# A change to a kernel

A Trainium2 kernel in raw Bass. Each change is traced through the code before it is run; then its result is given, and at the end why.

## The inputs

From the reference program:

~~~python
D_MODEL = 1024
BATCH = 1
SEQ = 256
DEPTH = 4
DEC_BATCH = 8
DEC_SEQ = 1
PAST_LEN = 1024
PAGE_SIZE = 128
N_MIXERS = 3
N_A = (DEPTH + 2) // 3
N_B = (DEPTH + 1) // 3
N_C = DEPTH // 3
EPS = 1e-6
F32 = jnp.float32
M_DINNER = 2 * D_MODEL
M_HEADDIM = 64
M_HEADS = M_DINNER // M_HEADDIM
M_GROUPS = 4
M_DSTATE = 128
M_CONV = 4
M_GN = M_GROUPS * M_DSTATE
M_CONV_DIM = M_DINNER + 2 * M_GN
M_PROJ = M_DINNER + M_CONV_DIM + M_HEADS
M_CHUNK = 128
N_HEADS = 16
HEAD_DIM = D_MODEL // N_HEADS
KV_HEADS = 4
HPG = N_HEADS // KV_HEADS
KV_DIM = KV_HEADS * HEAD_DIM
CMP_BLOCK = 32
CMP_STRIDE = 16
SEL_BLOCK = 64
SEL_TOPK = 16
WINDOW = 512
SEL_QBLK = 32
WIN_QBLK = 128
NSA_PROJ = N_HEADS * HEAD_DIM + 6 * KV_DIM + 3 * N_HEADS
SCALE = HEAD_DIM ** -0.5
REL_BUCKETS = 32
REL_MAX_DIST = 128
H_DK = 128
H_HEADS = D_MODEL // H_DK
H_DV = D_MODEL // H_HEADS
H_CHUNK = 32
MOE_GROUPS = 4
MOE_EPG = 4
MOE_EXPERTS = MOE_GROUPS * MOE_EPG
MOE_TOPK = 2
MOE_FF = 512
~~~

The reference program's inputs, by name, type and shape:

~~~text
x_prompt: float32 [1, 256, 1024]
x_sample: float32 [8, 1, 1024]
state_ssm: float32 [2, 8, 32, 64, 128]
state_conv: float32 [2, 8, 3, 3072]
cache_kv_cmp: float32 [1, 80, 128, 2, 4, 64]
cache_kv_sel: float32 [1, 80, 128, 2, 4, 64]
cache_kv_win: float32 [1, 8, 512, 2, 4, 64]
state_hgrn: float32 [1, 8, 8, 128, 128]
page_table: int32 [8, 8]
norm_g: float32 [4, 2, 1024]
rel_table: float32 [32, 16]
m_w_in: float32 [2, 1024, 5152]
m_conv_w: float32 [2, 4, 3072]
m_conv_b: float32 [2, 3072]
m_dt_bias: float32 [2, 32]
m_a_log: float32 [2, 32]
m_d: float32 [2, 32]
m_norm_g: float32 [2, 2048]
m_w_out: float32 [2, 2048, 1024]
n_w_in: float32 [1, 1024, 2608]
n_q_g: float32 [1, 64]
n_k_g: float32 [1, 3, 64]
n_cmp_pe: float32 [1, 2, 32, 64]
n_cmp_w1: float32 [1, 2, 2048, 64]
n_cmp_w2: float32 [1, 2, 64, 64]
n_w_out: float32 [1, 1024, 1024]
h_w_in: float32 [1, 1024, 4096]
h_lb: float32 [4, 1024]
h_norm_g: float32 [1, 128]
h_w_out: float32 [1, 1024, 1024]
moe_w_rg: float32 [4, 1024, 4]
moe_b_rg: float32 [4, 4]
moe_w_re: float32 [4, 1024, 16]
moe_b_re: float32 [4, 16]
moe_w1: float32 [4, 16, 1024, 512]
moe_w3: float32 [4, 16, 1024, 512]
moe_w2: float32 [4, 16, 512, 1024]
~~~

## The kernel

This version passes the check below. Parts that the changes do not touch are left out, as marked.

~~~python
import math
from contextlib import ExitStack, contextmanager
import numpy as np
import concourse.bass as bass
from concourse import mybir
ALU = mybir.AluOpType
ACT = mybir.ActivationFunctionType
AX = mybir.AxisListType
F32 = mybir.dt.float32
I32 = mybir.dt.int32
U32 = mybir.dt.uint32
D = 1024
LP = 256
NB = 8
T = LP + NB
KT = D // 128
# ... lines 17 to 20 left out
NCH = 24
# ... lines 22 to 32 left out
HC = 32
NHC = LP // HC
HBS = 4
# ... lines 36 to 41 stand in the diff
LATE = 10
QUEUE = SLOTS + LATE
PARTS_OF_PAIR = 12
FILLS = PARTS_OF_PAIR * NE // 2 // QUEUE
SLOT = 2048
EK = D // 128
# ... lines 48 to 53 left out
def constants():
# ... lines 55 to 80 left out
    c["slot_no"] = np.tile(np.arange(2 * CAP) - UNTAKEN * 1.0, (128, 1))
# ... lines 82 to 88 left out
    off, at = {}, 0
# ... lines 90 to 110 left out
class Count:
# ... lines 112 to 114 left out
    def one(self):
        self.n += self.step
        return self.sem, self.step
    def of(self, i, per, k):
        return self.sem, i * (per * self.step) + (self.start + k * self.step)
    def now(self):
        return self.sem, self.turn + self.n
    def at(self, k):
        return self.sem, self.start + k * self.step
# ... lines 124 to 131 left out
class Core:
    def __init__(self, nc, ctx):
        self.nc, self.ctx, self.counts, self.blocks = nc, ctx, {}, 0
        self.owned, self.spare, self.made = {}, {}, 0
        self.bank = [ctx.enter_context(nc.psum_tensor(f"bank{i}", [128, 512], F32)) for i in range(8)]
    def sb(self, name, shape, dt=F32, ctx=None):
        return (ctx or self.ctx).enter_context(self.nc.sbuf_tensor(name, shape, dt))
    def count(self, name, step=1):
        if name not in self.counts:
            self.counts[name] = Count(self.ctx.enter_context(self.nc.semaphore(name)), step)
        return self.counts[name]
    @contextmanager
    def own(self):
        def count(name, step=1, soft=False):
            if name not in self.owned:
                spare = self.spare.setdefault((step, soft), [])
                if spare:
                    c = spare.pop()
                else:
                    c = Count(self.ctx.enter_context(self.nc.semaphore(f"own_{self.made}")), step)
                    self.made += 1
                c.start, c.soft = c.n, soft
                self.owned[name] = c
            return self.owned[name]
# ... lines 156 to 171 left out
        self.core = core
# ... lines 173 to 207 left out
def build(nc, I, O):
    with ExitStack() as ctx:
        core = Core(nc, ctx)
        sb, count, bank = core.sb, core.count, core.bank
# ... lines 212 to 214 left out
        xT = sb("xT", [128, KT, T])
# ... lines 216 to 221 left out
        def cst(name):
            a, n = coff[name]
            return consts[:, a:a + n]
# ... lines 225 to 227 left out
        ident, ones = cst("ident"), cst("ones")
# ... lines 229 to 267 left out
            def link(ins):
                ins.then_inc(*c.one())
                eng.wait_ge(*c.now())
                return ins
# ... lines 272 to 378 left out
def ssd_layer(env, count, j, layer):
    (nc, core, I, O, W, cst, par, xT, uT, eps, scratch, linker, ident, ones, w_dt) = (
        env[k] for k in ("nc", "core", "I", "O", "W", "cst", "par", "xT", "uT", "eps", "scratch", "linker", "ident", "ones", "w_dt"))
    bank = core.bank
# ... lines 383 to 390 left out
    conv_begun, dec_added, conv_silu = count("conv_begun"), count("dec_added"), count("conv_silu")
# ... lines 392 to 411 left out
    x_squared, x_sums, x_root, u_done = count("x_squared"), count("x_sums"), count("x_root"), count("u_done")
# ... lines 413 to 424 left out
    with ExitStack() as st:
        def sb(name, shape, dt=F32):
            return core.sb(n + name, shape, dt, st)
# ... lines 428 to 460 left out
        with core.block() as block:
# ... lines 462 to 728 left out
            def _(act):
# ... lines 730 to 748 left out
                def scale(i):
# ... lines 750 to 866 left out
            def _(dve):
                env["scale_u"](layer)
                link = linker(dve, dt_dve)
                def conv(p):
# ... lines 871 to 873 left out
                    for k in (2, 1, 0):
                        s = 3 - k
                        ins = nc.vector.scalar_tensor_tensor(out=o[:, s:LP], in0=ps[:, 0:LP - s], scalar=par("conv_w", (j * NCH + c) * 4 + k),
# ... lines 877 to 880 left out
                    ins.then_inc(*tile_taken.one())
                def conv_dec(g):
                    a = CI + 4 * g if g < 2 else 4 * (g - 2)
                    dve.wait_ge(*tile_taken.at(4 * g + 4))
                    nc.vector.tensor_tensor(xbc[:, a:a + 4, LP:T], xbc[:, a:a + 4, LP:T], pre[:, a:a + 4], ALU.add).then_inc(*dec_added.one())
# ... lines 886 to 902 left out
                def sum_y(i):
                    dve.wait_ge(*h_read.at(i + 1))
                    nc.vector.tensor_reduce(ys[:, i], tmp[:, i % 2], AX.X, ALU.add).then_inc(*tmp_read.one())
                def weigh(u):
# ... lines 907 to 911 left out
                    for out, r in ((xdt, 0), (xdd, 32)):
                        ins = nc.vector.tensor_tensor(out[:, u % 2].rearrange("p (h d) -> p h d", h=8), src,
                                                      nat[:, u % 2, r + 8 * g:r + 8 * g + 8].rearrange("p (h o) -> p h o", o=1).to_broadcast([128, 8, 64]),
                                                      ALU.mult)
                    ins.then_inc(*x_weighed.one())
# ... lines 917 to 1015 left out
                for t in range(KT):
# ... lines 1017 to 1019 left out
                    nc.vector.tensor_tensor(xT[:, t], xT[:, t], part[t % 2], ALU.add).then_inc(*out_added.one())
# ... lines 1021 to 1023 left out
def moe(env, layer):
    (nc, core, I, O, W, cst, par, xT, uT, eps, scratch, linker, ident, ones) = (
        env[k] for k in ("nc", "core", "I", "O", "W", "cst", "par", "xT", "uT", "eps", "scratch", "linker", "ident", "ones"))
    count, bank = core.count, core.bank
    pe_done, act_done, dve_done = (count(n) for n in ("pe_done", "act_done", "dve_done"))
    n = f"e{layer}_"
    TT = 3
    tok0 = (T - 128, 0, 128)
    PAIR = 2 * CAP
    PAIRS = NE // 2
    FOUR = 4
    with ExitStack() as st:
        def sb(name, shape, dt=F32):
            return core.sb(n + name, shape, dt, st)
# ... lines 1038 to 1044 left out
        comb = sb("comb", [128, TT, 16])
        taken = sb("taken", [128, TT + 1, NE])
        row = sb("row", [128, TT * NE])
        most = sb("most", [128, 1])
        crowded = sb("crowded", [1, 1], mybir.dt.int32)
        u_nat = sb("u_nat", [128, TT, EK, 128])
# ... lines 1051 to 1057 stand in the diff
        halves = tuple((t, h) for t in range(TT) for h in range(2))
        mark = {}
        first = W.used
# ... lines 1061 to 1073 left out
        def in_room(at, shape):
            size = math.prod(shape[1:])
            names = "abcd"[:len(shape) - 1]
            flat = room[0:shape[0], at:at + size]
            return flat.rearrange(f"p ({' '.join(names)}) -> p {' '.join(names)}", **dict(zip(names, shape[1:])))
# ... lines 1079 to 1083 left out
        pos, base = sb("pos", [128, 2, NE]), sb("base", [128, TT, NE])
        held = sb("held", [128, 2, NE])
        spot, jump, bound = (sb(name, [128, 2, PAIRS]) for name in ("spot", "jump", "bound"))
        slot, weight = sb("slot", [128, TT, PAIRS]), sb("weight", [128, TT, PAIRS])
        from_prompt, from_last = sb("from_prompt", [128, 2, CAP]), sb("from_last", [128, 2, CAP], I32)
        xg = in_room(648, [128, EK, PAIR])
        sg = in_room(1672, [PAIR, FF])
# ... lines 1091 to 1105 stand in the diff
            _, full, _, parts, fills = place(number(p, key))
            return full.sem, 16 * parts * (fills + 1)
        def full_in(g, p, key):
# ... lines 1109 to 1116 left out
        gate_filled, up_filled, turned, down_filled = count("gate_filled"), count("up_filled"), count("turned"), count("down_filled")
        gathered, back_filled, weights_turned = count("gathered"), count("back_filled"), count("weights_turned")
        gate_ready, hT_ready, yg_ready, from_row_ready = count("gate_ready"), count("hT_ready"), count("yg_ready"), count("from_row_ready")
# ... lines 1120 to 1125 stand in the diff
        norms = [{name: count(f"{name}_{way}") for name in ("x_squared", "x_norm_step")} for way in ("gathered", "dense")]
        dense_total = {h_filled: 4 * NE, y_filled: 8 * NE, comb_turned: 1, silu_done: 4 * NE, h_used: 4 * NE + 2, weighted: 4 * NE + 2,
# ... lines 1128 to 1136 stand in the diff
            for c, total in (("x_squared", KT), ("x_norm_step", 4)):
                gathered_total[norms[0][c]] = dense_total[norms[1][c]] = total
        if layer == 3:
            for way, totals in zip(y_sent, (gathered_total, dense_total)):
                totals[way] = 16 * KT
        def store_y(act, sent, ended):
            for c in range(KT):
                act.wait_ge(*ended(c))
                act.dma_start(O["yT"][:, c], xT[:, c]).then_inc(*sent.one())
        def square_x(act, norm, b, ended):
            for c in range(KT):
# ... lines 1148 to 1150 left out
                nc.scalar.activation(x_sq[:, c], xT[:, c], ACT.Square).then_inc(*norm["x_squared"].one())
            act.wait_ge(*norm["x_norm_step"].at(1))
            nc.scalar.activation(x_rs[:], bank[b][:, 0:env["QT4"]], ACT.Sqrt, bias=eps[:, 0:1], scale=1.0 / D).then_inc(*norm["x_norm_step"].one())
        def sum_x(pe, norm, b):
            for c in range(KT):
                pe.wait_ge(*norm["x_squared"].at(c + 1))
                mm = env["sum_quarters"](b, c, x_sq[:, c])
            mm.then_inc(*norm["x_norm_step"].one())
            env["keep_warm"](ones, xT[:, 0], 2)
            pe.wait_ge(*norm["x_norm_step"].at(3))
            env["spread_quarters"](x_rs[:]).then_inc(*norm["x_norm_step"].one())
        def norm_x(dve, norm):
            dve.wait_ge(*norm["x_norm_step"].at(2))
            nc.vector.reciprocal(x_rs[:], x_rs[:]).then_inc(*norm["x_norm_step"].one())
        def only(norm, *names):
            return tuple(norm[name] for name in names) if layer < 3 else ()
        def stored(way):
            return (y_sent[way],) if layer == 3 else ()
        def leave(eng, totals, counts):
            for c in counts:
                eng.sem_inc(c.sem, totals[c])
        with core.block() as block:
# ... lines 1173 to 1183 left out
            def _(dve):
                link = linker(dve, dve_done)
                TTn = nc.vector.tensor_tensor
# ... lines 1187 to 1211 left out
                link(nc.vector.scalar_tensor_tensor(out=row[:], in0=taken[:, 0:TT].rearrange("p t e -> p (t e)"), scalar=-float(UNTAKEN),
                                                    in1=bank[0][:, 0:TT * NE], op0=ALU.mult, op1=ALU.add))
                first, second = slice(0, PAIRS), slice(PAIRS, NE)
                rows = row[:].rearrange("p (t e) -> p t e", t=TT)
                def rows_to_first(ready):
                    place_of = row[:].rearrange("p (t e q) -> p t e q", t=TT, e=2)[:, :, :, 0:1]
# ... lines 1218 to 1231 stand in the diff
                    link(nc.vector.tensor_scalar(base[:, 2], bank[0][:, TT * NE:(TT + 1) * NE], -float(UNTAKEN), None, ALU.add))
                    link(nc.vector.tensor_scalar(pos[:].rearrange("p t e -> p (t e)"), bank[0][:, NE:TT * NE], -float(UNTAKEN), None, ALU.add))
                def free_places(done):
                    link = linker(dve, done)
                    link(TTn(pos[:], pos[:], base[:, 0:2], ALU.subtract))
                    link(TTn(held[:], base[:, 1:3], base[:, 0:2], ALU.subtract))
                    link(TTn(spot[:], pos[:, :, first], pos[:, :, second], ALU.add))
# ... lines 1239 to 1241 left out
                    link(TTn(bound[:], base[:, 0:2, second], held[:, :, first], ALU.subtract))
                    link(nc.vector.scalar_tensor_tensor(out=bound[:], in0=spot[:], scalar=-float(CAP), in1=bound[:], op0=ALU.add, op1=ALU.is_ge))
                    link(TTn(bound[:], bound[:], held[:, :, second], ALU.mult))
                    link(TTn(spot[:], spot[:], jump[:], ALU.add))
                    link(TTn(spot[:], spot[:], bound[:], ALU.add))
                    link(TTn(jump[:], taken[:, 1:TT, first], taken[:, 1:TT, second], ALU.add))
                    link(nc.vector.scalar_tensor_tensor(out=spot[:], in0=jump[:], scalar=2.0 * UNTAKEN, in1=spot[:], op0=ALU.mult, op1=ALU.add))
# ... lines 1249 to 1260 stand in the diff
                                            places.to_broadcast([128, NE, NB]), ALU.is_equal).then_inc(*first_rows.one())
                def add_decode(h, p):
                    few = xg[:, 4 * h:4 * h + 4].rearrange("p k (e r) -> p k e r", e=2)[:, :, :, 0:NB]
                    decode = x_dec[:, 4 * h:4 * h + 4].rearrange("p k (e q) r -> p k e (q r)", e=2)[:, :, :, bass.ds(p * NB, NB)]
                    nc.vector.tensor_tensor(few, few, decode, ALU.add).then_inc(*xg_ready.one())
                def fill_first(h):
                    nc.vector.tensor_copy(xg[:, 4 * h:4 * h + 4], bank[X[h]][:].rearrange("p (k r) -> p k r", k=4)).then_inc(*xg_copied.one())
                    dve.wait_ge(*xg_copied.now())
                    add_decode(h, 0)
                def fill(p):
                    def spread(mask):
                        return mask[:].rearrange("p (o e) r -> p o (e r)", o=1).to_broadcast([128, 4, PAIR])
                    dve.wait_ge(*to_row_ready.now())
                    for h in range(2):
                        dve.wait_ge(*gathered.of(p, 2, 3 + h))
                        nc.vector.tensor_tensor(xg[:, 4 * h:4 * h + 4], bank[Y[h]][:].rearrange("p (k r) -> p k r", k=4), spread(from_prompt), ALU.mult) \
                            .then_inc(*xg_copied.one())
                    for h in range(2):
                        dve.wait_ge(*xg_copied.now())
                        nc.vector.tensor_copy(v[:, 0, 7:8], v[:, 0, 5:6])
                        nc.vector.copy_predicated(xg[:, 4 * h:4 * h + 4], spread(from_last), bank[X[h]][:].rearrange("p (k r) -> p k r", k=4)) \
                            .then_inc(*xg_copied.one())
                        dve.wait_ge(*xg_copied.now())
                        add_decode(h, p + 1)
                def rows_from(p):
                    nc.vector.tensor_tensor(w_row[:].rearrange("p t e r -> p t (e r)"), to_row[:, p % 2].rearrange("p t e r -> p t (e r)"),
                                            weight[:, :, bass.ds(p, 1)].to_broadcast([128, TT, PAIR]), ALU.mult).then_inc(*w_row_ready.one())
                    dve.wait_ge(*w_row_ready.now())
# ... lines 1289 to 1299 left out
                def pair(p, last):
# ... lines 1301 to 1304 left out
                    dve.wait_ge(*up_filled.of(p, 1, 1))
                    dve.sem_inc(*free_of(p, ("moe_w3", 1, 1)))
                    dve.wait_ge(*gate_ready.of(p, 1, 1))
# ... lines 1308 to 1331 stand in the diff
                def gathered_program():
                    for _ in range(4):
                        dve.sem_inc(*x_added.one())
                    for h in range(2):
                        dve.wait_ge(*dec_gathered.at(1 + h))
                        nc.vector.tensor_copy(x_dec[:, 4 * h:4 * h + 4].rearrange("p k e r -> p k (e r)"),
                                              bank[DEC[h]][:].rearrange("p (k c) -> p k c", k=4)).then_inc(*dec_kept.one())
                        dve.wait_ge(*dec_kept.at(1 + h))
                        dve.wait_ge(*gathered.at(1 + h))
                        fill_first(h)
                    combine(comb_done)
# ... lines 1343 to 1348 stand in the diff
                def gathered_end():
                    add_last()
                    if layer < 3:
                        norm_x(dve, norms[0])
                def dense_program():
# ... lines 1354 to 1363 left out
                    with dve.Fori(0, PAIRS // FOUR) as turn, weighted.each(turn, 8 * FOUR, PAIRS // FOUR), h_used.each(turn, 8 * FOUR, PAIRS // FOUR), \
                            y_used.each(turn, 16 * FOUR, PAIRS // FOUR):
                        for p, j in ((p, j) for p in range(FOUR) for j in range(2)):
                            cb = combb[:, bass.ds(turn * FOUR + (p + PAIRS * j), 1)].rearrange("p e t -> p (e t)")
                            for f in range(4):
                                dve.wait_ge(*silu_done.of(turn, 8 * FOUR, 8 * p + 4 * j + f + 1))
# ... lines 1370 to 1372 left out
                            for c in range(8):
                                dve.wait_ge(*y_filled.of(turn, 16 * FOUR, 16 * p + 8 * j + c + 1))
                                if c == 7:
                                    for h in range(2):
                                        dve.sem_inc(*free_of(p, ("moe_w2", h, j)))
                                nc.vector.tensor_tensor(xT[:, c], xT[:, c], bank[4 + c % 4][:, 0:T], ALU.add).then_inc(*y_used.one())
                    if layer < 3:
                        norm_x(dve, norms[1])
                    leave(dve, gathered_total, (hg_ready, xg_ready, x_added, w_row_ready, to_row_ready, comb_done, dec_added, dec_kept, xg_copied, *only(norms[0], "x_norm_step")))
                first_places()
                rows_to_first(first_rows)
                link(nc.vector.tensor_reduce(most[:], bank[0][:, TT * NE:(TT + 1) * NE], AX.X, ALU.max))
                link(nc.vector.tensor_scalar(crowded[:], most[0:1], CROWDED_FROM + 0.5, None, ALU.is_gt))
                mark["crowded"] = dve_done.now()
# ... lines 1387 to 1403 left out
            def _(pe):
# ... lines 1405 to 1415 left out
                nc.tensor.matmul(bank[0][:, 0:(TT + 1) * NE], cst("earlier"), at, start=True, stop=False)
# ... lines 1417 to 1420 left out
                nc.tensor.matmul(bank[1][:, NE:2 * NE], ones, at[:, 0:NE], start=False, stop=True, skip_group_check=True).then_inc(*pe_done.one())
# ... lines 1422 to 1439 left out
                def pair(p, last):
                    for h in range(2):
                        pe.wait_ge(*xg_ready.of(p, 2, h + 1))
                        for name, b in (("moe_w1", GATE), ("moe_w3", UP)):
                            for j in range(2):
                                pe.wait_ge(*full_at(p, (name, h, j)))
                            if h == 0:
                                pe.wait_ge(*x_added.at(4 * p + (1 if b == GATE else 2)))
                            for k in range(EK // 2):
                                for j in range(2):
# ... lines 1450 to 1452 left out
                                    if k == EK // 2 - 1 and not (h == 1 and j == 1):
# ... lines 1454 to 1456 left out
                    pe.wait_ge(*x_added.at(4 * p + 4))
                    if last:
                        pe.wait_ge(*w_row_ready.at(1))
# ... lines 1460 to 1484 stand in the diff
                    for f in range(EF):
                        mm = nc.tensor.transpose(bank[HT][:, PAIR * f:PAIR * f + PAIR], hg[:, f:FF:EF], ident)
# ... lines 1487 to 1489 left out
                    pe.wait_ge(*hT_ready.of(p, 1, 1))
# ... lines 1491 to 1500 left out
                    for f in range(2):
                        for c in range(2):
                            if f == 0 and not last:
                                pe.wait_ge(*xg_copied.of(p, 4, 3 + c))
# ... lines 1505 to 1507 left out
                    for c in range(2):
                        for f in (2, 3):
# ... lines 1510 to 1516 stand in the diff
                                for i in (2 * half, 2 * half + 1):
                                    pe.wait_ge(*x_added.at(4 * p + i + 1))
                                    for c in (2 * i, 2 * i + 1):
                                        o = LP * (c % 2) + 128 * (t - 1)
# ... lines 1521 to 1537 stand in the diff
                def gathered_program():
                    pe.wait_ge(*act_done.at(7))
                    gather_first(0)
                    gather_first(1)
                    for p in range(PAIRS - 1):
# ... lines 1543 to 1547 left out
                def dense_program():
# ... lines 1549 to 1559 left out
                    pe.wait_ge(*u_copied.at(EK))
                    with pe.Fori(0, PAIRS // FOUR) as turn, h_filled.each(turn, 8 * FOUR, PAIRS // FOUR), y_filled.each(turn, 16 * FOUR, PAIRS // FOUR):
                        for p, j in ((p, j) for p in range(FOUR) for j in range(2)):
# ... lines 1563 to 1565 left out
                            for f in range(4):
                                pe.wait_ge(*h_used.of(turn, 8 * FOUR, 8 * p + 4 * j + f + 1))
# ... lines 1568 to 1573 left out
                            pe.wait_ge(*h_used.of(turn, 8 * FOUR, 2 + 8 * p + 4 * j + 4))
                            for c in range(8):
                                pe.wait_ge(*y_used.of(turn, 16 * FOUR, 16 * p + 8 * j + c + 1))
# ... lines 1577 to 1601 left out
            def _(act):
                nc.scalar.activation(one(6), turned_logits[:, :, 32:33], ACT.Sqrt, bias=eps[:, 0:1], scale=1.0 / D).then_inc(*act_done.one())
                act.wait_ge(*mark["roots"])
                for q, (t, h) in enumerate(halves):
                    if q >= 2:
                        act.wait_ge(*pe_done.at(q - 1))
                    nc.scalar.activation(u_nat[:, t].rearrange("t k (c i) -> t c i k", c=KT)[:, 4 * h:4 * h + 4],
                                         bank[TURN[t][h]][:].rearrange("t (c i k) -> t c i k", c=4, k=EK), ACT.Copy,
                                         scale=v[:, t, 5:6]).then_inc(*act_done.one())
                act.wait_ge(*mark["exponents"])
                nc.scalar.activation(ex[:], ex[:], ACT.Exp).then_inc(*act_done.one())
# ... lines 1613 to 1624 stand in the diff
                        return
                    for c in range(2):
                        act.wait_ge(*down_filled.of(p, 2, c + 1))
# ... lines 1628 to 1637 stand in the diff
                    leave(act, dense_total, (silu_done, comb_spread, u_copied, *only(norms[1], "x_squared"), *stored(1)))
                def gathered_end():
                    for c in range(2):
                        act.wait_ge(*down_filled.of(PAIRS - 1, 2, c + 1))
                        if c == 1:
                            act.sem_inc(*free_of(PAIRS - 1, ("moe_w2", 1, 1)))
                        nc.scalar.activation(yg[:, 512 * c:512 * c + 512], bank[Y[c]][:], ACT.Copy).then_inc(*yg_ready.one())
# ... lines 1645 to 1648 left out
                def dense_program():
                    act.wait_ge(*combT_ready.at(2))
                    act.dma_start(d_comb, combT[:]).then_inc(*comb_spread.one())
                    for k in range(EK):
                        act.wait_ge(*u_turned.at(k + 1))
                        nc.scalar.activation(uT[:, k], bank[4 + k % 4][:, 0:T], ACT.Copy).then_inc(*u_copied.one())
                    act.wait_ge(*comb_spread.now())
                    act.dma_start(combb[:], d_comb.rearrange("(o e) t -> o e t", o=1).to_broadcast([128, NE, T])).then_inc(*comb_spread.one())
                    with act.Fori(0, PAIRS // FOUR) as turn, silu_done.each(turn, 8 * FOUR, PAIRS // FOUR):
                        for p, j in ((p, j) for p in range(FOUR) for j in range(2)):
                            for f in range(4):
                                act.wait_ge(*h_filled.of(turn, 8 * FOUR, 8 * p + 4 * j + f + 1))
# ... lines 1661 to 1664 left out
                                act.wait_ge(*weighted.of(turn, 8 * FOUR, 8 * p + 4 * j + f + 1))
                                nc.scalar.activation(sl[:, f % 2], bank[f % 2][:, 0:T], ACT.Silu).then_inc(*silu_done.one())
                    if layer < 3:
# ... lines 1668 to 1674 stand in the diff
                act.br_lt(is_crowded, 1, on_true=usual, on_false=rare)
                with nc.body(usual, valid_engines=[mybir.EngineType.Activation]):
                    gathered_program()
# ... lines 1678 to 1689 left out
def nsa_layer(env, count):
    (nc, core, I, O, W, cst, par, xT, uT, eps, scratch, linker, ident, ones) = (
        env[k] for k in ("nc", "core", "I", "O", "W", "cst", "par", "xT", "uT", "eps", "scratch", "linker", "ident", "ones"))
    shared, bank = core.count, core.bank
# ... lines 1694 to 1715 left out
        count(n) for n in ("vrep_done", "kcp_done", "q_turned", "c_filled", "c_dve", "c_exped", "c_turned", "c_kept"))
# ... lines 1717 to 1722 left out
    with ExitStack() as layer:
        def sb(name, shape, dt=F32, ctx=layer):
            return core.sb("n_" + name, shape, dt, ctx)
# ... lines 1726 to 1748 left out
        with ExitStack() as st:
# ... lines 1750 to 1779 left out
            def load_pages(eng, cache, b, dst, loaded, cols, waits):
# ... lines 1781 to 1785 left out
                for k, v in enumerate(numbers):
                    eng.dma_start(dst[:, k:k + 1], cache[bass.ds(v, 1), :, cols].rearrange("n p c -> p n c")).then_inc(*loaded.one())
# ... lines 1788 to 1800 left out
            def load_part(eng, n):
                b, half = seq_of(n), n // (2 * NB)
# ... lines 1803 to 1828 left out
            with core.block() as block:
# ... lines 1830 to 2319 left out
                def _(act):
# ... lines 2321 to 2335 left out
                    def half(k):
# ... lines 2337 to 2399 left out
        with ExitStack() as st:
# ... lines 2401 to 2404 left out
            with core.block() as block:
# ... lines 2406 to 2513 left out
                def _(act):
                    def exps(u):
                        t = UNITS[u // 2][0]
                        act.wait_ge(*added.at(4 * u + 4))
                        for g2 in range(2):
                            for h in range(2):
                                sh = s[:, u % 4, g2, h, 0:128 * (t + 1)]
                                k = 2 * g2 + h
                                ins = nc.scalar.activation(sh, sh, ACT.Exp, bias=stt[:, u % 4, 0, k:k + 1], accum_out=stt[:, u % 4, 1, k:k + 1])
# ... lines 2523 to 2551 left out
        x_gained, x_squared, x_sums, lg_kept = count("x_gained"), count("x_squared"), count("x_sums"), count("lg_kept")
# ... lines 2553 to 2605 left out
def hgrn_layer(env, count, layer):
    (nc, core, I, O, W, cst, par, xT, uT, eps, scratch, linker, ident, ones) = (
        env[k] for k in ("nc", "core", "I", "O", "W", "cst", "par", "xT", "uT", "eps", "scratch", "linker", "ident", "ones"))
    bank = core.bank
# ... lines 2610 to 2629 left out
    x_squared, x_sums, x_root, u_done = count("x_squared"), count("x_sums"), count("x_root"), count("u_done")
# ... lines 2631 to 2635 left out
    with ExitStack() as st:
        def sb(name, shape, dt=F32):
            return core.sb("h_" + name, shape, dt, st)
# ... lines 2639 to 2660 left out
        with core.block() as block:
# ... lines 2662 to 2892 left out
            def _(act):
# ... lines 2894 to 2899 left out
                def scale(b):
# ... lines 2901 to 3003 left out
            def _(dve):
# ... lines 3005 to 3034 left out
                bound = linker(dve, lb_dve)
# ... lines 3036 to 3195 left out
    I = {k: nc.dram_tensor("in_" + k, a.shape, mybir.dt.from_np(a.dtype), kind="ExternalInput").ap() for k, a in arrays.items()}
# ... lines 3197 to 3200 left out
~~~

## The check

Each version is built for the chip and then run in the instruction-level simulator with its race detector on. The run must end, and the outputs must be finite and agree with the reference within bounds. A version can fail by a data race, a semaphore race, a deadlock, NaN or inf, wrong values, a read of memory that it has not written, or a refusal by the build. The simulator fills memory that was never written with NaN and refuses most reads of bytes that still belong to an earlier tile.

## Change 1, to the kernel above

~~~diff
--- before.py
+++ after.py
@@ -36,6 +36,7 @@
 NE = 16
 FF = 512
 CAP = 64
+LEAST = 1e-30
 UNTAKEN = 1000
 CROWDED_FROM = CAP
 SLOTS = 6
@@ -1051,7 +1052,7 @@
         to_row = sb("to_row", [128, 2, TT, 2, CAP])
         to_first = sb("to_first", [128, NE, NB])
         room = sb("room", [128, 6280])
-        turner, dec_to, dec_sum = sb("turner", [128, 128 + 2 * PAIRS]), sb("dec_to", [128, PAIRS, 32]), sb("dec_sum", [128, D // 4])
+        facing, dec_w = sb("facing", [128, 2, 2, CAP]), sb("dec_w", [128, NB])
         def one(c):
             return v[:, :, c:c + 1]
         turned_logits = bank[1][:, 0:64 * TT].rearrange("p (t c) -> p t c", t=TT)
@@ -1091,15 +1092,14 @@
         hg = in_room(2184, [PAIR, FF])
         hT = in_room(2696, [128, EF, PAIR])
         yg = in_room(3208, [PAIR, D])
-        x_dec = in_room(4232, [128, EK, NE, NB])
-        turns, yg_dec, yg_far = in_room(0, [PAIR, 320]), in_room(1672, [PAIR, D]), in_room(5256, [PAIR, D])
-        BACK = 128 + 2 * PAIRS
+        collect = in_room(4232, [NE * NB, D])
+        x_dec = u_nat[:, 0].rearrange("p k (e r) -> p k e r", e=NE)
+        turns, slot_weight = in_room(0, [PAIR, 2, 128]), in_room(256, [PAIR, 2])
+        yg_dec, yg_far = in_room(1672, [PAIR, D]), in_room(5256, [PAIR, D])
         def back_to(t):
-            return turns[:, BACK * (t - 1):BACK * (t - 1) + 128]
-        def weight_in(t, p):
-            a = BACK * (t - 1) + 128 + PAIRS * (t - 1) + p
-            return turns[:, a:a + 1]
-        back_dec = turns[:, 2 * BACK:2 * BACK + 32]
+            return turns[:, t - 1]
+        def weight_in(t):
+            return slot_weight[:, t - 1:t]
         GATE, UP, HT, SPARE, Y, X = 0, 1, 2, 3, (4, 5), (6, 7)
         DEC, TURN = (HT, SPARE), ((HT, SPARE), X, Y)
         def full_at(p, key):
@@ -1120,6 +1120,7 @@
         hg_ready, xg_ready, x_added, w_row_ready = count("hg_ready"), count("xg_ready"), count("x_added"), count("w_row_ready")
         to_row_ready, first_rows, comb_done = count("to_row_ready"), count("first_rows"), count("comb_done")
         dec_made, dec_added = count("dec_made"), count("dec_added")
+        dec_turned, dec_sent = count("dec_turned"), count("dec_sent", 16)
         dec_gathered, dec_kept, xg_copied = count("dec_gathered"), count("dec_kept"), count("xg_copied")
         comb_made = count("comb_made")
         y_sent = [count("out_sent", 16), count("misc_dma", 16)]
@@ -1128,9 +1129,9 @@
                        y_used: 8 * NE + 4, combT_ready: 2, comb_spread: 32, u_turned: EK, u_copied: EK, comb_made: 6}
         gathered_total = {gate_filled: PAIRS, up_filled: PAIRS, turned: PAIRS, down_filled: 2 * PAIRS, gathered: 2 * PAIRS,
                           back_filled: 4 * (PAIRS - 1) + KT, weights_turned: PAIRS, gate_ready: PAIRS, hT_ready: PAIRS,
-                          yg_ready: 6 * (PAIRS - 1) + 2, dec_made: PAIRS, dec_added: PAIRS,
-                          from_row_ready: PAIRS, hg_ready: PAIRS, xg_ready: 2 * PAIRS, x_added: 4 + 4 * (PAIRS - 1) + KT, w_row_ready: 1,
-                          to_row_ready: 1 + 3 * (PAIRS - 1), comb_done: 6 + 16 + 5, dec_kept: 2, xg_copied: 2 + 4 * (PAIRS - 1)}
+                          yg_ready: 6 * (PAIRS - 1) + 2, dec_made: 1, dec_added: 1, dec_turned: 1, dec_sent: 16 * 2 * (PAIRS - 1),
+                          from_row_ready: 2 * (PAIRS - 1) + 1, hg_ready: PAIRS, xg_ready: 2 * PAIRS, x_added: 4 + 4 * (PAIRS - 1) + KT, w_row_ready: 1,
+                          to_row_ready: 2 + 4 * (PAIRS - 2) + 3, comb_done: 6 + 16 + 3, dec_kept: 3, xg_copied: 2 + 4 * (PAIRS - 1)}
         if layer < 3:
             x_sq = u_nat[:].rearrange("p t k i -> p (t k i)")[:, 0:KT * T].rearrange("p (k t) -> p k t", k=KT)
             x_rs = sb("x_rs", [128, env["QT4"]])
@@ -1218,14 +1219,20 @@
                     nc.vector.tensor_tensor(to_row[:, 1], cst("slot_no")[:, 0:CAP].rearrange("p (a b r) -> p a b r", a=1, b=1).to_broadcast([128, TT, 2, CAP]),
                                             place_of.to_broadcast([128, TT, 2, CAP]), ALU.is_equal).then_inc(*ready.one())
                 def rows_to(p):
-                    nc.vector.tensor_tensor(to_row[:, p % 2].rearrange("p t e r -> p t (e r)"), cst("slot_no").rearrange("p (o r) -> p o r", o=1).to_broadcast([128, TT, PAIR]),
-                                            slot[:, :, bass.ds(p, 1)].to_broadcast([128, TT, PAIR]), ALU.is_equal).then_inc(*to_row_ready.one())
+                    a = 0 if p == PAIRS - 1 else 1
+                    nc.vector.tensor_tensor(to_row[:, p % 2, a:TT].rearrange("p t e r -> p t (e r)"),
+                                            cst("slot_no").rearrange("p (o r) -> p o r", o=1).to_broadcast([128, TT - a, PAIR]),
+                                            slot[:, a:TT, bass.ds(p, 1)].to_broadcast([128, TT - a, PAIR]), ALU.is_equal).then_inc(*to_row_ready.one())
                     if p == 0:
                         return
                     numbers = cst("slot_no")[:, 0:CAP].rearrange("p (o r) -> p o r", o=1).to_broadcast([128, 2, CAP])
                     for mask, k in ((from_prompt, 0), (from_last, 1)):
                         bound = base[:, k].rearrange("p (e q) -> p e q", e=2)[:, :, bass.ds(p, 1)].to_broadcast([128, 2, CAP])
                         nc.vector.tensor_tensor(mask[:], numbers, bound, ALU.is_ge).then_inc(*to_row_ready.one())
+                def face(p):
+                    dve.wait_ge(*to_row_ready.now())
+                    nc.vector.tensor_tensor(facing[:].rearrange("p t e r -> p t (e r)"), to_row[:, p % 2, 1:TT].rearrange("p t e r -> p t (e r)"),
+                                            bound[:, :, bass.ds(p, 1)].to_broadcast([128, 2, PAIR]), ALU.mult).then_inc(*to_row_ready.one())
                 def save_places():
                     dve.wait_ge(*pe_done.at(6))
                     link(nc.vector.tensor_scalar(base[:, 0:2].rearrange("p t e -> p (t e)"), bank[1][:, 0:2 * NE], -float(UNTAKEN), None, ALU.add))
@@ -1249,12 +1256,9 @@
                     link(nc.vector.scalar_tensor_tensor(out=slot[:], in0=rows[:, :, second], scalar=float(CAP), in1=rows[:, :, first], op0=ALU.add, op1=ALU.min))
                     link(TTn(slot[:, 1:TT], slot[:, 1:TT], spot[:], ALU.min))
                     link(TTn(weight[:], comb[:, :, first], comb[:, :, second], ALU.add))
-                    link(nc.vector.tensor_copy(turner[:, 0:128], ident))
-                    link(nc.vector.tensor_copy(turner[:, 128:128 + PAIRS], weight[:, 1]))
-                    link(nc.vector.tensor_copy(turner[:, 128 + PAIRS:], weight[:, 2]))
-                    link(nc.vector.memset(dec_to[:], 0.0))
-                    link(TTn(dec_to[:, :, 0:NB], ident[:, 128 - NB:128].rearrange("p (o b) -> p o b", o=1).to_broadcast([128, PAIRS, NB]),
-                             weight[:, 0].rearrange("p (a o) -> p a o", o=1).to_broadcast([128, PAIRS, NB]), ALU.mult))
+                    link(nc.vector.tensor_scalar(jump[:], jump[:], -1.0, None, ALU.add))
+                    link(nc.vector.scalar_tensor_tensor(out=bound[:], in0=weight[:, 1:TT], scalar=LEAST, in1=jump[:], op0=ALU.max, op1=ALU.add))
+                    link(TTn(to_first[:], to_first[:], comb[:, 0].rearrange("p (e o) -> p e o", o=1).to_broadcast([128, NE, NB]), ALU.mult))
                 def first_places():
                     places = row[:, 0:NE].rearrange("p (e o) -> p e o", o=1)
                     nc.vector.tensor_tensor(to_first[:], cst("slot_no")[:, 0:NB].rearrange("p (o r) -> p o r", o=1).to_broadcast([128, NE, NB]),
@@ -1308,24 +1312,21 @@
                     nc.vector.tensor_tensor(hg[:], sg[:], bank[UP][:], ALU.mult).then_inc(*hg_ready.one())
                     if not last:
                         fill(p)
+                        dve.wait_ge(*weights_turned.of(p, 1, 1))
+                        facing_slots = bank[SPARE][:, 0:2 * 128].rearrange("p (t i) -> p t i", t=2)
+                        nc.vector.tensor_scalar(turns[:], facing_slots, 0.0, None, ALU.not_equal).then_inc(*from_row_ready.one())
+                        nc.vector.tensor_reduce(slot_weight[:], facing_slots, AX.X, ALU.max).then_inc(*from_row_ready.one())
+                        if p + 1 < PAIRS - 1:
+                            face(p + 1)
                         for i, b in enumerate((GATE, UP, HT, SPARE)):
                             dve.wait_ge(*back_filled.at(4 * p + i + 1))
                             nc.vector.tensor_tensor(xT[:, 2 * i:2 * i + 2, 0:LP], xT[:, 2 * i:2 * i + 2, 0:LP], bank[b][:].rearrange("p (c t) -> p c t", c=2),
                                                     ALU.add).then_inc(*x_added.one())
-                        dve.wait_ge(*dec_made.at(p + 1))
-                        made = bank[Y[0]][:, 0:D // 4]
-                        if p == 0:
-                            nc.vector.tensor_copy(dec_sum[:], made).then_inc(*dec_added.one())
-                        else:
-                            dve.wait_ge(*dec_added.at(p))
-                            nc.vector.tensor_tensor(dec_sum[:], dec_sum[:], made, ALU.add).then_inc(*dec_added.one())
                 def add_last():
-                    dve.wait_ge(*dec_made.at(PAIRS))
-                    last_tokens = xT[:, :, LP:T].rearrange("p (g h) b -> p h g b", h=2)
-                    for h in range(2):
-                        ins = nc.vector.tensor_tensor(last_tokens[:, h], last_tokens[:, h], bank[X[0]][:, 32 * h:32 * h + 32].rearrange("p (g b) -> p g b", g=4), ALU.add)
-                    ins.then_inc(*dec_added.one())
-                    dve.wait_ge(*dec_added.at(PAIRS))
+                    dve.wait_ge(*dec_made.at(1))
+                    nc.vector.tensor_tensor(xT[:, :, LP:T], xT[:, :, LP:T], bank[X[0]][:, 0:KT * NB].rearrange("p (c b) -> p c b", c=KT), ALU.add) \
+                        .then_inc(*dec_added.one())
+                    dve.wait_ge(*dec_added.at(1))
                     for c in range(KT):
                         dve.wait_ge(*back_filled.at(4 * (PAIRS - 1) + c + 1))
                         nc.vector.tensor_tensor(xT[:, c], xT[:, c], bank[(GATE, UP, HT, SPARE)[c % 4]][:, 0:T], ALU.add).then_inc(*x_added.one())
@@ -1343,6 +1344,8 @@
                     free_places(comb_done)
                     dve.wait_ge(*comb_done.now())
                     rows_to(0)
+                    face(0)
+                    nc.vector.memset(collect[:], 0.0).then_inc(*dec_kept.one())
                     for p in range(PAIRS):
                         pair(p, p == PAIRS - 1)
                     leave(dve, dense_total, (h_used, weighted, y_used, combT_ready, comb_made, *only(norms[1], "x_norm_step")))
@@ -1460,25 +1463,23 @@
                         for t in range(TT):
                             mm = nc.tensor.transpose(bank[SPARE][:, tok0[t]:tok0[t] + 128], w_row[:, t].rearrange("p e r -> p (e r)"), ident)
                     else:
+                        pe.wait_ge(*to_row_ready.at(4 * p + 2))
                         if p == 0:
-                            pe.wait_ge(*comb_done.at(6 + 16 + 5))
-                        pe.wait_ge(*to_row_ready.at(3 * p + 1))
-                        for t in (1, 2):
-                            nc.tensor.matmul(bank[SPARE][:, BACK * (t - 1):BACK * t], to_row[:, p % 2, t].rearrange("p e r -> p (e r)"), turner[:],
-                                             start=True, stop=True)
-                        mm = nc.tensor.matmul(bank[SPARE][:, 2 * BACK:2 * BACK + 32], to_row[:, p % 2, 0].rearrange("p e r -> p (e r)"), dec_to[:, p],
-                                              start=True, stop=True)
+                            pe.wait_ge(*comb_done.at(6 + 16 + 3))
+                            nc.tensor.transpose(bank[SPARE][:, 256:384], to_first[:].rearrange("p e r -> p (e r)"), ident)
+                        for t in range(2):
+                            mm = nc.tensor.transpose(bank[SPARE][:, 128 * t:128 * t + 128], facing[:, t].rearrange("p e r -> p (e r)"), ident)
                     mm.then_inc(*weights_turned.one())
                     if last:
-                        pe.wait_ge(*dec_added.at(PAIRS - 1))
-                        for h in range(2):
-                            mm = nc.tensor.matmul(bank[X[0]][:, 32 * h:32 * h + 32], dec_sum[:, 128 * h:128 * h + 128],
-                                                  ident.rearrange("p (g r) -> p g r", g=4)[:, :, 0:NB], start=True, stop=True)
+                        pe.wait_ge(*dec_turned.at(1))
+                        pe.wait_ge(*dec_sent.at(2 * (PAIRS - 1)))
+                        for c in range(KT):
+                            mm = nc.tensor.matmul(bank[X[0]][:, NB * c:NB * c + NB], collect[:, 128 * c:128 * c + 128], dec_w[:], start=True, stop=True)
                         mm.then_inc(*dec_made.one())
                     else:
-                        pe.wait_ge(*to_row_ready.at(3 * p + 2))
+                        pe.wait_ge(*to_row_ready.at(4 * p + 3))
                         if p:
-                            pe.wait_ge(*dec_added.at(p))
+                            pe.wait_ge(*yg_ready.at(6 * p))
                         gather(p + 1, 0)
                     pe.wait_ge(*hg_ready.of(p, 1, 1))
                     pe.wait_ge(*x_added.at(4 * p + 3))
@@ -1510,7 +1511,7 @@
                             mm = down(f, c)
                         mm.then_inc(*down_filled.one())
                     if not last:
-                        pe.wait_ge(*from_row_ready.at(p + 1))
+                        pe.wait_ge(*from_row_ready.at(2 * p + 1))
                         for half in range(2):
                             for k, (t, rows) in enumerate(((1, yg), (2, yg_far))):
                                 pe.wait_ge(*yg_ready.at(6 * p + 3 * half + k + 1))
@@ -1521,17 +1522,12 @@
                                         mm = nc.tensor.transpose(bank[(GATE, UP, HT, SPARE)[i]][:, o:o + 128], rows[:, 128 * c:128 * c + 128], back_to(t))
                                     if k:
                                         mm.then_inc(*back_filled.one())
-                        pe.wait_ge(*yg_ready.at(6 * p + 6))
-                        for g in range(4):
-                            mm = nc.tensor.matmul(bank[Y[0]][32 * g:32 * g + 32, 0:D // 4], back_dec, yg_dec[:, D // 4 * g:D // 4 * g + D // 4],
-                                                  start=True, stop=True)
-                        mm.then_inc(*dec_made.one())
                         return
                     for c in range(KT):
                         if c % 4 == 0:
                             pe.wait_ge(*yg_ready.at(6 * p + 1 + c // 4))
                         if c == 0:
-                            pe.wait_ge(*from_row_ready.at(p + 1))
+                            pe.wait_ge(*from_row_ready.at(2 * p + 1))
                         pe.wait_ge(*x_added.at(4 * p + c + 1))
                         nc.tensor.matmul(bank[(GATE, UP, HT, SPARE)[c % 4]][:, 0:T], yg[:, 128 * c:128 * c + 128],
                                          from_row[:], start=True, stop=True).then_inc(*back_filled.one())
@@ -1613,12 +1609,14 @@
                 def pair(p, last):
                     act.wait_ge(*gate_filled.of(p, 1, 1))
                     act.sem_inc(*free_of(p, ("moe_w1", 1, 1)))
+                    if p:
+                        act.wait_ge(*dec_sent.at(2 * p))
                     nc.scalar.activation(sg[:], bank[GATE][:], ACT.Silu).then_inc(*gate_ready.one())
                     act.wait_ge(*weights_turned.of(p, 1, 1))
                     if last:
                         nc.scalar.activation(from_row[:], bank[SPARE][:, 0:T], ACT.Copy).then_inc(*from_row_ready.one())
-                    else:
-                        nc.scalar.activation(turns[:], bank[SPARE][:, 0:320], ACT.Copy).then_inc(*from_row_ready.one())
+                    elif p == 0:
+                        nc.scalar.activation(dec_w[:], bank[SPARE][:, 384 - NB:384], ACT.Copy).then_inc(*dec_turned.one())
                     act.wait_ge(*turned.of(p, 1, 1))
                     nc.scalar.activation(hT[:], bank[HT][:].rearrange("p (f r) -> p f r", f=EF), ACT.Copy).then_inc(*hT_ready.one())
                     if last:
@@ -1628,10 +1626,15 @@
                         if c == 1:
                             act.sem_inc(*free_of(p, ("moe_w2", 1, 1)))
                         half = slice(512 * c, 512 * c + 512)
-                        act.wait_ge(*from_row_ready.at(p + 1))
-                        nc.scalar.activation(yg[:, half], bank[Y[c]][:], ACT.Copy, scale=weight_in(1, p)).then_inc(*yg_ready.one())
-                        nc.scalar.activation(yg_far[:, half], bank[Y[c]][:], ACT.Copy, scale=weight_in(2, p)).then_inc(*yg_ready.one())
+                        act.wait_ge(*from_row_ready.at(2 * p + 2))
+                        nc.scalar.activation(yg[:, half], bank[Y[c]][:], ACT.Copy, scale=weight_in(1)).then_inc(*yg_ready.one())
+                        nc.scalar.activation(yg_far[:, half], bank[Y[c]][:], ACT.Copy, scale=weight_in(2)).then_inc(*yg_ready.one())
                         nc.scalar.activation(yg_dec[:, half], bank[Y[c]][:], ACT.Copy).then_inc(*yg_ready.one())
+                    act.wait_ge(*yg_ready.now())
+                    act.wait_ge(*dec_kept.at(3))
+                    for j in range(2):
+                        e = p + PAIRS * j
+                        act.dma_start(collect[NB * e:NB * e + NB], yg_dec[CAP * j:CAP * j + NB]).then_inc(*dec_sent.one())
                 def gathered_program():
                     for p in range(PAIRS):
                         pair(p, p == PAIRS - 1)
@@ -1668,7 +1671,7 @@
                         square_x(act, norms[1], 1, lambda c: y_used.at(4 + KT * (NE - 1) + c + 1))
                     else:
                         store_y(act, y_sent[1], lambda c: y_used.at(4 + KT * (NE - 1) + c + 1))
-                    leave(act, gathered_total, (gate_ready, hT_ready, yg_ready, from_row_ready, *only(norms[0], "x_squared"), *stored(0)))
+                    leave(act, gathered_total, (gate_ready, hT_ready, yg_ready, from_row_ready, dec_turned, dec_sent, *only(norms[0], "x_squared"), *stored(0)))
                 act.wait_ge(*mark["crowded"])
                 is_crowded = act.value_load(crowded[0:1, 0:1], min_val=0, max_val=1)
                 usual, rare, end, after = (f"{n}act_{way}" for way in ("usual", "rare", "end", "after"))
~~~

### Trace

1. Hunks in order.
- `LEAST` is new. `turner`, `dec_to` and `dec_sum` (656 words per partition) give way to `facing` and `dec_w` (264).
- `collect` takes room 4232..5256. `x_dec` moves onto `u_nat[:, 0]`. `turns` is 0..256 and `slot_weight` 256..258.
- `dec_turned` and `dec_sent` are new, and the totals change.
- `rows_to` skips tile 0 before the last pair. `face` is new.
- `free_places` has a new tail, and `to_first` is scaled in place.
- DVE builds `turns` and `slot_weight`, and `add_last` reads `X[0]` once.
- PE transposes `facing` and `to_first` into SPARE. Waits move.
- ACT sends `yg_dec` rows to `collect` by DMA, and `leave` grows.

2. Values. For pair p, `jump` is 1 for a token taken by the pair and 0 otherwise. After `-1.0`, `bound = max(weight, 1e-30) + jump` gives the weight, or about -1. Both `jump` and `bound` were last read by linked instructions. `rows_to` has a local `bound`, but `face` is a separate function and sees the outer one. Tiles 1 and 2 of `to_row` carry one slot per token, since untaken tokens get free places. Each slot row of the transposed `facing` then has one nonzero: `not_equal` gives the permutation, and `max` gives the weight, or 0 against -1. The values match the removed products.

3. Decode path. `to_first` is [token, (e r)]; its transpose fills SPARE 256:384, and tokens 120..127 of tile 0 (`tok0[0]` = 136) are the decode tokens 256..263, so columns 376:384 are right. Pair p sends slots 0..7 and 64..71 of `yg_dec` to rows 8p and 8(p+8). Experts 7 and 15 are never sent; their rows stay zero from the `memset`, and the last pair carries decode through `from_row`, for which `rows_to(7)` has a = 0. Shapes: `collect[:, 128c..]` by `dec_w` [128, 8] gives [128, 8] at columns 8c of `X[0]`, 64 in all, matching the `add_last` view.

4. Does scaling `to_first` overtake PE's read? DVE waits on `dec_gathered.at(1)` and `.at(2)` before `combine`, so the decode gathers are complete.

5. Is `x_dec` over `u_nat[:, 0]` written while PE still needs it? The write for h = 0 covers k 0..3 after `dec_gathered.at(1)`; the gather for h = 1 fills `DEC[1]`, whose four k are 4..7. The write does precede `gathered.at(1 + h)`, so a tile-0 read by the first pair's gather would race. The gather bodies are left out, yet `add_decode(h, 0)` adds the decode rows to that gather, and `add_decode(h, p + 1)` does so for later pairs; including tile 0 would count them twice. The same reasoning covers the unwritten tile 0 of `to_row[:, 0]`. Printed lines show no conflict. `x_sq` reuses these bytes only after the final adds.

6. `to_row_ready`: `rows_to(0)` makes 1 and `face(0)` 2. Assuming `rows_to(p + 1)` still opens pair p (its call is in left-out lines), it makes 4p+3 to 4p+5, and `face(p + 1)` makes 4p+6. PE's `at(4 * p + 2)` is `face(p)` and `at(4 * p + 3)` is the next pair's `to_row`. Total 2 + 21 + 6 = 29, and the constant is 2 + 24 + 3 = 29. `comb_done` loses five links and gains three: 27 becomes 25, agreeing with `6 + 16 + 3`.

7. `from_row_ready`: DVE adds two for each of seven pairs, ACT one in the last: 15. At p = 6 ACT waited for 14, so the fifteenth cannot come early. PE waits only for 2p+1 before the back transposes; can it overwrite SPARE under `tensor_reduce`? It next waits on `yg_ready.at(6 * p + 1)`, whose activation waited for 2p+2. Closed.

8. Removed wait `dec_added.at(p)` guarded `Y[0]`. Its replacement `yg_ready.at(6 * p)` means all six activations of pair p-1 have read both Y banks. In the last pair, `dec_sent.at(14)` = 224 follows pair 6's activations, so writing Y there is safe. `X[0]` was last read by `fill(6)`, behind `xg_ready`.

9. DMA. `yg_ready.now()` follows the sixth activation, and `dec_kept.at(3)` is the memset. The semaphore goes up by 32 per pair, and waits ask for 32p only. Pair p's DMAs are issued after ACT's `dec_sent.at(2 * p)`, so a later DMA cannot fill an earlier count. The Trainium skill, in DMA: Bandwidth & Descriptors, says only the full increment shows that data landed; that is what is waited for. `yg_dec` overlays `sg` and `hg`: ACT's Silu sits behind the wait, and DVE writes `hg` behind `gate_ready`. PE's final 224 covers all fourteen transfers.

10. WAR on room 0..258. PE's reads of `turns` for p-1 precede `weights_turned` of p. ACT's scale reads end with `yg_ready` 6(p-1)+5, which PE waits for before the last back transposes, and DVE waited for those. `w_row` in the last pair follows the same chain. `facing` is rewritten only after `weights_turned` of p.

11. Cycle? ACT's yg needs DVE's reduce; that needs `fill(p)`, which needs gathers PE issues after `weights_turned`. PE's down products need `xg_copied`, from that fill. `dec_sent` needs only ACT's earlier issue. No printed wait closes a loop, assuming the second gather stays ahead of the down products.

12. SPARE at p = 0: ACT reads 376:384 for `dec_w` and DVE reads 0:256, both behind `weights_turned`. DVE comes later through `fill(0)`, but no printed line orders the two. The Trainium skill, in PSUM — Partial Sum Buffer, says two engines reading one bank and quadrant together collide on silicon. ACT's read is eight columns and sits just after the turn, while DVE first needs eight or more gather matmuls and several wide operations. Two reads are not a data race in the usual sense; whether the simulator flags them is not printed. This stays the main risk.

13. Legality and leaving. `tensor_scalar` and `tensor_reduce` read one PSUM operand and write SBUF fp32; the scales are [128, 1]. The SBUF-to-SBUF DMA uses partition slices. `dec_kept` is 3, `dec_added` 1, `dec_made` 1, `dec_sent` 224, and ACT leaves the two new ones for the dense way. Space shrinks.

14. Weighing: counts, values and lifetimes close. The riskiest new access is the DMA read of `yg_dec` over `sg` and `hg`, closed by `act.wait_ge(*dec_sent.at(2 * p))`. The unordered pair of SPARE reads is the leftover doubt, ahead of the unseen gather bodies. The forecast is a pass.

Verdict before the run: it passes the check (chance of passing: 77 in 100).

### Result

The version failed with a data race.

~~~text
PsumBankConflict: PSUM bank conflict (core 0): DVE READ(bank3) and the earlier Activation READ(bank3) both use PSUM bank 3, partitions 0-31, and nothing orders them: the earlier instruction is Activation instruction #376 and engine DVE is only synchronized with Activation instructions through #375.
Prior Instruction I-5952 : ACT Activation wait:S[weights_turned]>=1 out=[dt.float32@e0_dec_w_set:[[8, 128], [1, 8]]] in=[dt.float32@bank3_set+376:[[512, 128], [1, 8]], 0, 1, 0] func=ActivationFunctionType.Copy  update:S[dec_turned]++1
Current Instruction I-2739 : DVE TensorScalarPtr wait:S[weights_turned]>=1 out=[dt.float32@e0_room_set:[[6280, 128], [1, 256]]] in=[dt.float32@bank3_set:[[512, 128], [1, 256]], 0] op0=AluOpType.not_equal reverse0=False op1=AluOpType.bypass reverse1=False apply_transpose=False is_tensor_scalar_addr=False is_scalar_tensor_tensor=False is_tensor_tensor_scan=False negate_second_output=False  update:S[from_row_ready]++1
~~~

## Trying a fix

Step 12 found this fault. In pair 0, ACT #376 reads bank3 columns 376:384 into `dec_w` and DVE reads 0:256 into `turns`; both wait only for `weights_turned` >= 1. DVE knows ACT through #375, so it must also wait for `dec_turned`.

~~~diff
--- before.py
+++ after.py
@@ -1314,4 +1314,6 @@
                         fill(p)
                         dve.wait_ge(*weights_turned.of(p, 1, 1))
+                        if p == 0:
+                            dve.wait_ge(*dec_turned.at(1))
                         facing_slots = bank[SPARE][:, 0:2 * 128].rearrange("p (t i) -> p t i", t=2)
                         nc.vector.tensor_scalar(turns[:], facing_slots, 0.0, None, ALU.not_equal).then_inc(*from_row_ready.one())
~~~

The increment of `dec_turned` comes with the copy to `dec_w`, so both DVE reads of SPARE now follow it. ACT reaches that copy after `gate_filled` and `weights_turned`, which need nothing that DVE does later, so no cycle appears. No count or space changes, and ACT reads SPARE again only in the last pair. The remaining doubt is a second fault further on, in the new DMA, the overlays or left-out lines; traced waits cover the printed uses, so a pass is likely. Chance of passing: 84 in 100.

The patched version passed the check.

The run confirms that making DVE wait for `dec_turned` in pair 0 is enough for the check; the patched version was not run on a chip. It cures the fault: the two readers of SPARE are now ordered. It gives up only the overlap of ACT's `dec_w` copy with DVE's first SPARE read in pair 0, which is the forbidden one. The rest of the change stays, and the printed lines show no other place to mend.

## Why change 1 failed

The deciding rule is in the Trainium skill, "PSUM — Partial Sum Buffer": two engines may not use one bank and quadrant at once, two reads and disjoint columns included.

The kernel before the change had only ACT read the SPARE turns there. DVE touched SPARE later, behind `back_filled`.

On a chip, reads that overlap in time would raise `PSUM_COLLISION` and mostly return wrong data. Nothing rules the overlap out. Whether this timing produces it is not run.

The trace in hindsight. Step 12 found the exact pair, "no printed line orders the two", and then let it go with "Two reads are not a data race in the usual sense". The check's list does not name a bank conflict, but the result reports this one under a data race, and the page that step 12 cites includes reads against reads. The step also relied on time: ACT's read is short and DVE has work first. Delay is not order. In the failing version the printed lines have one waiter for `dec_turned`, PE's `pe.wait_ge(*dec_turned.at(1))` in the last pair, and none on DVE.

Step 14 carried the error on: it named the `yg_dec` DMA as the riskiest access and called the SPARE reads a "leftover doubt", though they were the only unordered pair found.

The recounts of 29 for `to_row_ready`, 25 for `comb_done` and 15 for `from_row_ready` hold. The patched version keeps those counts and the DMA scheme.

To carry over. When a change gives a second engine an access to a PSUM bank and quadrant that another engine also uses, look for a wait that orders the two. A wait of both for the same PE count does not order them, and disjoint columns, read-only use and a likely delay do not replace it.
